# A change to a kernel

A Trainium2 kernel in raw Bass. Each change is traced through the code before it is run; then its result is given, and at the end why.

## The inputs

From the reference program:

~~~python
D_MODEL = 2048
BATCH = 1
SEQ = 256
DEPTH = 1
N_Q_HEADS = 16
N_KV_HEADS = 4
Q_GROUP = N_Q_HEADS // N_KV_HEADS
HEAD_DIM = 128
WINDOW = 128
BLOCK = 128
ATTN_WIDTH = N_Q_HEADS * HEAD_DIM
KV_WIDTH = N_KV_HEADS * HEAD_DIM
SSM_WIDTH = D_MODEL // 2
SSM_GROUP = 16
SSM_GROUPS = SSM_WIDTH // SSM_GROUP
SSM_STATE = 64
DT_MIN = 1e-3
DT_MAX = 1e-1
PEER_HEADS = 8
N_KEYS = 128
N_EXPERTS = N_KEYS * N_KEYS
PEER_QDIM = 256
PEER_HALF = PEER_QDIM // 2
PEER_TOPK = 16
PEER_TOKEN_BLOCK = 128
RMS_EPS = 1e-6
IN_WIDTH = ATTN_WIDTH + 2 * KV_WIDTH + SSM_WIDTH + 2 * D_MODEL
IN_SPLITS = (ATTN_WIDTH, ATTN_WIDTH + KV_WIDTH, ATTN_WIDTH + 2 * KV_WIDTH,
             ATTN_WIDTH + 2 * KV_WIDTH + SSM_WIDTH,
             ATTN_WIDTH + 2 * KV_WIDTH + SSM_WIDTH + D_MODEL)
MIX_WIDTH = D_MODEL
ATTN_WIDTH_2 = MIX_WIDTH // 2
REC_WIDTH = MIX_WIDTH - ATTN_WIDTH_2
N_ATTN_HEADS = 8
V_HEAD_DIM = ATTN_WIDTH_2 // N_ATTN_HEADS
QK_NOPE_DIM = 128
QK_ROPE_DIM = 64
Q_BLOCK = 128
def setup_inputs(seed=0):
    out = dict(first_inputs(seed))
    for name, value in second_inputs(seed + 1).items():
        if name != "x":
            out[name + "_2"] = value
    return out
def setup_inputs(seed=0):
    import zlib
    import numpy as np
    out = dict(_drawn_inputs(seed))
    spreads = {}
    factors = {'mix_norm_g': 3.569,
     'q_norm_g': 6.414,
     'k_norm_g': 6.442,
     'attn_sink': 3.943,
     'ssm_a_re': 64.0,
     'q_norm_g_2': 2.703,
     'k_head_norm_g_2': 2.68,
     'b_rgate_2': 6.192,
     'b_igate_2': 2.901,
     'ffn_norm_g_2': 7.547,
     'ssm_b_re': 2.902,
     'ssm_b_im': 2.893,
     'ssm_c_re': 2.805,
     'ssm_c_im': 2.923,
     'ffn_norm_g': 4.398,
     'conv_b_2': 3.257,
     'attn_out_norm_g_2': 2.903,
     'rec_out_norm_g_2': 2.909}
    for name, (base, spread) in spreads.items():
        noise = np.random.default_rng([zlib.crc32(name.encode()), seed]).standard_normal(out[name].shape)
        drawn = base * np.exp(spread * noise) if base else spread * noise
        out[name] = __import__('jax').numpy.asarray(drawn.astype(out[name].dtype))
    for name, factor in factors.items():
        out[name] = (out[name] * factor).astype(out[name].dtype)
    return out
~~~

## The kernel

This version passes the check below. Parts that the changes do not touch are left out, as marked.

~~~python
from contextlib import ExitStack
import numpy as np
import concourse.bass as bass
from concourse import mybir
F32 = mybir.dt.float32
I32 = mybir.dt.int32
U32 = mybir.dt.uint32
ALU = mybir.AluOpType
ACT = mybir.ActivationFunctionType
AX = mybir.AxisListType.X
ds = bass.ds
P = 128
T = 256
NT = T // P
D = 2048
KD = D // P
SLOTS = 8
SLOT = 2048
# ... lines 19 to 22 left out
HUGE = 1e30
NQ, NKV, HD, WINDOW = 16, 4, 128, 128
GQ = NQ // NKV
SSM_W = 1024
SSM_K = SSM_W // P
# ... lines 28 to 34 stand in the diff
W_C = Q_LORA + KV_LORA + ROPE
# ... lines 36 to 41 left out
R_U, R_QKV, R_GATE, R_GLU, R_AO, R_WO, R_PQ = 0, 1, 4, 8, 10, 12, 14
R_IN2, R_MID, R_WO2, R_PQ2 = 16, 19, 20, 22
# ... lines 44 to 46 left out
class Steps:
    def __init__(self, eng, sem):
        self.eng, self.sem, self.n = eng, sem, 0
    def add(self, ins):
        ins.then_inc(self.sem, 1)
        self.n += 1
        return self.n
    def wait(self, upto=None):
        upto = self.n if upto is None else upto
        if upto:
            self.eng.wait_ge(self.sem, upto)
    def link(self, ins):
        self.add(ins)
        self.wait()
    def clear(self):
# ... lines 62 to 67 stand in the diff
        def sb(name, cols, dt=F32):
            return ctx.enter_context(nc.sbuf_tensor(name, [P, cols], dt))
        def sem(name):
            return ctx.enter_context(nc.semaphore(name))
        wring = sb("wring", SLOTS * SLOT)
        big = sb("big", SLOTS * SLOT)
        xs = sb("xs", NT * D)
# ... lines 75 to 81 stand in the diff
        h = hs[:, :].rearrange("p (t c) -> p t c", t=NT)
        hT = ht[:, :].rearrange("p (k n) -> p k n", k=KD)
# ... lines 84 to 87 left out
        ident = cn[:, 0:128]
        iota_t = cn[:, 128:384]
# ... lines 90 to 93 left out
        sink = cn[:, 562:578]
        nsink = cn[:, 578:594]
        ssm_d = cn[:, 594:602]
        stat = cn[:, 602:634]
# ... lines 98 to 103 stand in the diff
        mb = psum[6:8]
        x_loaded = sem("x_loaded")
        small_loaded = sem("small_loaded")
        wfull = [sem(f"wfull{b}") for b in range(SLOTS)]
        wused = [sem(f"wused{b}") for b in range(SLOTS)]
# ... lines 109 to 113 left out
        h_ready = sem("h_ready")
# ... lines 115 to 161 left out
        sk_evac = sem("key_scores_evacuated")
# ... lines 163 to 172 stand in the diff
        par_ready = sem("par_ready")
# ... lines 174 to 207 left out
        turn_over = sem("turn_over")
        gain = sc[:, 0:D]
        def cut(base, sizes):
            at, res = base, []
            for n in sizes:
                res.append((at, at + n))
                at += n
            return res
# ... lines 216 to 243 left out
        glu_sg = big[:, 14336:15360].rearrange("p (t c) -> p t c", t=NT)
        q_bank, k_bank, pt_bank, o_bank = tb, mb[0], tb[0], tb[1]
        UA = NT * GQ
# ... lines 247 to 258 stand in the diff
        q2 = big[:, 5760:8832].rearrange("p (t h c) -> p t h c", t=NT, h=NH2)
        kv2 = big[:, 8832:12928].rearrange("p (t h c) -> p t h c", t=NT, h=NH2)
        cT = big[:, 12928:14464].rearrange("p (k n) -> p k n", k=6)
        g_cq, g_ckv = big[:, 14464:14976], big[:, 14976:15232]
# ... lines 263 to 265 left out
        rnd = big[:, 15778:15906].rearrange("p (j t c) -> p j t c", j=2, t=NT)
# ... lines 267 to 313 left out
        def _(sp):
# ... lines 315 to 324 left out
            for t in range(NT):
                sp.dma_start(x[:, t, :], a["x"][0, t * P:(t + 1) * P, :]).then_inc(x_loaded, 16)
# ... lines 327 to 331 left out
            with sp.Fori(0, 2) as i:
                for b in range(SLOTS):
                    w = w_ga if b % 4 < 2 else w_gb
                    k = (b % 2) * KS
                    fill(b, w[:, k:k + KS, ds(i * 1024 + (b // 4) * 512, 512)], i + R_GLU)
            with sp.Fori(0, 2) as i:
                fill_round(w_ao, i + R_AO, i * 1024)
            with sp.Fori(0, 2) as i:
# ... lines 340 to 345 stand in the diff
                    lo, hi = ((0, 512), (512, W_C))[g] if r == 0 else (W_C + (2 * r - 2 + g) * 512,
# ... lines 347 to 352 left out
            sp.wait_ge(wused[7], R_MID)
            sp.sem_inc(wfull[7], 16)
            for r, k0 in ((0, 8), (1, 0)):
                for b in range(SLOTS):
                    k = k0 + (b % 2) * KS
# ... lines 358 to 372 stand in the diff
                                      pattern=[[-1, P]], channel_multiplier=1))
            st.link(pool.iota(iota_t, pattern=[[1, T]], base=0, channel_multiplier=0,
                             allow_small_or_imprecise_dtypes=True))
            for half in range(2):
                rows = slice(64 * half, 64 * half + 64)
# ... lines 378 to 383 left out
            st.wait()
            pool.sem_inc(consts_ready, 1)
# ... lines 386 to 397 left out
            pool.sem_inc(dist_ready, 1)
            pool.wait_ge(dist_ready, 2)
            for sign in (1, -1):
# ... lines 401 to 422 stand in the diff
                    np.float32(ROPE_THETA) ** np.float32(-i / np.float32(ROPE // 2)))))
            st.wait()
            pool.sem_inc(inv_ready, 1)
            pool.wait_ge(qk2_msq, 1)
            st.link(pool.memset(causal, 0.0))
            for lo in (0, 2 * P):
                st.link(pool.affine_select(out=causal[:, lo:lo + P], in_=causal[:, lo:lo + P], compare_op=ALU.is_ge,
# ... lines 430 to 437 stand in the diff
                g, per = b // 4, kt // KS
                if b % per == 0 and used is not None:
# ... lines 440 to 442 left out
                for kk in range(KS):
                    k = (b % per) * KS + kk
                    for t in range(NT):
                        mm = pe.matmul(dense_bank[2 * pair + t][:, 0:w_cols], lhs[:, k, t * P:(t + 1) * P],
                                       wslot[:, b, kk * w_cols:(kk + 1) * w_cols], start=(k == 0),
                                       stop=(k == kt - 1))
                mm.then_inc(wused[b], 1)
# ... lines 450 to 608 left out
            def peer_scores(layer, r_pq, b_pq):
# ... lines 610 to 615 left out
                for n in range(4):
                    if n >= 2:
                        pe.wait_ge(keys_evac, 4 * layer + n - 1)
                    for j in range(4):
                        i = n * 4 + j
                        tr = pe.transpose(tb[n % 2][:, j * P:(j + 1) * P], key_n[:, i // 2, i % 2, :], ident)
                    tr.then_inc(keys_t, 1)
                pe.wait_ge(keys_evac, 4 * layer + 4)
                for g in range(2):
                    pe.wait_ge(pair_evac[g], 2 * b_pq + 4)
                for n in range(8):
                    if n >= 2:
                        pe.wait_ge(sk_evac, 8 * layer + n - 1)
                    for j in range(4):
                        t, i = n // 4, (n % 4) * 4 + j
# ... lines 631 to 637 stand in the diff
                for hh in range(NH2):
                    if hh >= 2:
                        pe.wait_ge(gate_act, 2 * (hh - 1))
                    for g in range(2):
                        mm = pe.matmul(mb[hh % 2][:, g * T:(g + 1) * T], w_gates[:, g, hh, :], xcT[:, hh, :],
                                       start=(g == 0), stop=True, skip_group_check=True)
                    mm.then_inc(gate_mm, 1)
            pe.wait_ge(par_loaded, 16 * 7)
            pe.transpose(mb[0][:, 0:80], par_rows, ident[0:80, 0:80]).then_inc(par_t, 1)
# ... lines 647 to 693 left out
            with pe.Fori(0, NH2 // 2) as i2:
# ... lines 695 to 711 left out
                for e in range(2):
# ... lines 713 to 716 left out
                    tr.then_inc(pt2_done, 1)
                for e in range(2):
# ... lines 719 to 721 left out
                    for n, (t, key) in enumerate(((0, 0), (1, 0), (1, 1))):
                        mm = pe.matmul(dense_bank[e][:, t * P:(t + 1) * P], head_v[e][:, key, :],
                                       prob2T[e][:, n * P:(n + 1) * P], start=(n == 0), stop=(n != 1),
                                       skip_group_check=True)
                    mm.then_inc(o2_done, 1)
            for b in (6, 7):
                dense_slot(b, R_WO2, hT[:, 8:16, :], 2 * B_WO2 + 2, kt=8)
            branch_sums(att_sq, 2)
            pe.wait_ge(mixed_ready, 2)
# ... lines 731 to 736 stand in the diff
            def norm_rms(m):
# ... lines 738 to 860 left out
            def peer_head(layer, g, keys, r_pq, gain_after):
# ... lines 862 to 867 left out
                with act.Fori(0, 2) as i:
                    for g in range(2):
                        act.wait_ge(wused[4 * g + 3], i + r_pq + 1)
# ... lines 871 to 874 left out
                for n in range(4):
                    act.wait_ge(keys_t, 4 * layer + n + 1)
                    act.activation(keyT[:, n * 4:(n + 1) * 4, :].rearrange("p j c -> p (j c)"), tb[n % 2][:, :],
                                   ACT.Copy).then_inc(keys_evac, 1)
                for n in range(8):
                    act.wait_ge(sk_done, 8 * layer + n + 1)
                    act.activation(kscore[:, n * 512:(n + 1) * 512], mb[n % 2][:, :], ACT.Copy).then_inc(sk_evac, 1)
            def peer_soft(u, b):
# ... lines 883 to 904 stand in the diff
            act.dma_start(gain, a["mix_norm_g_2"][0].partition_broadcast(P)).then_inc(gain_loaded, 16)
            rows = 0
            for name in ("conv_w_2", "conv_b_2", "b_rgate_2", "b_igate_2", "lru_lambda_2", "attn_out_norm_g_2",
                         "rec_out_norm_g_2"):
                src = (a[name][0].rearrange("j (k p) -> (j k) p", p=P) if name == "conv_w_2"
                       else a[name][0].rearrange("(k p) -> k p", p=P))
                n = src.shape[0]
                act.dma_start(par_rows[rows:rows + n, :], src).then_inc(par_loaded, 16)
# ... lines 913 to 1023 left out
        def _(v):
            st = Steps(v, dve)
            v.sem_inc(bu_used, 2)
            v.sem_inc(de_ready, 2)
            v.sem_inc(y_evac, 1)
# ... lines 1029 to 1036 stand in the diff
                                                   stat[:, t:t + 1]))
                    v.tensor_scalar(stat[:, 2 + t:3 + t], stat[:, t:t + 1], 1.0 / D, EPS, ALU.mult,
                                    ALU.add).then_inc(msq_ready, 1)
                v.wait_ge(gain_loaded, 16 * (m + 1))
                for t in range(NT):
                    v.wait_ge(rms_ready, 2 * m + t + 1)
                    st.link(v.reciprocal(stat[:, 6 + t:7 + t], stat[:, 4 + t:5 + t]))
                    v.scalar_tensor_tensor(h[:, t, :], x[:, t, :], stat[:, 6 + t:7 + t], gain, ALU.mult,
                                           ALU.mult).then_inc(h_ready, 1)
# ... lines 1046 to 1094 left out
            def ssm_tile(k):
# ... lines 1096 to 1117 left out
                for s in range(8):
# ... lines 1119 to 1144 left out
                    st.wait(z3)
# ... lines 1146 to 1150 left out
                kk = ds(k, 1)
                v.scalar_tensor_tensor(yT[:, kk, :].rearrange("p a n -> p (a n)"),
                                       uT[:, kk, :].rearrange("p a n -> p (a n)"), ssm_d[:, kk],
                                       tb[1][:, 0:T], ALU.mult, ALU.add).then_inc(y_evac, 1)
                v.wait_ge(y_evac, k + 2)
                v.sem_inc(turn_over, 1)
# ... lines 1157 to 1162 stand in the diff
            v.scalar_tensor_tensor(dist, dist, -1.0, dist, ALU.mult, ALU.max).then_inc(dist_ready, 1)
# ... lines 1164 to 1167 left out
            st.wait()
# ... lines 1169 to 1228 left out
            with v.Fori(0, 2) as i:
                for g in range(2):
# ... lines 1231 to 1239 left out
                    st.wait()
                v.sem_inc(turn_over, 1)
                st.clear()
            v.sem_inc(merged_ready, 2)
            def add_to_x(r):
                with v.Fori(0, 2) as i:
                    for g in range(2):
                        v.wait_ge(wused[4 * g + 3], i + r + 1)
                        for t in range(NT):
                            xc = x[:, t, ds(i * 1024 + g * 512, 512)]
                            v.tensor_tensor(xc, dense_bank[2 * g + t][:, :], xc, ALU.add).then_inc(pair_evac[g], 1)
            add_to_x(R_WO)
# ... lines 1252 to 1272 stand in the diff
                pos = usub(rPU)
                st.link(v.max(top[:, 0:8], cand))
                st.add(v.max_index(pos[:, 0:8], top[:, 0:8], cand))
                st.link(v.match_replace(sub(rCB), top[:, 0:8], cand, -HUGE))
# ... lines 1277 to 1346 stand in the diff
            norm(2)
# ... lines 1348 to 1353 left out
            st.wait()
# ... lines 1355 to 1535 left out
            v.sem_inc(x_ready, 8)
            norm(3)
            peer_units(1)
def kernel(**inputs):
# ... lines 1540 to 1549 stand in the diff
    got = run_bass_kernel_spmd(nc, [arrays], core_ids=[0]).results
    return np.asarray(got[0]["out0"])
~~~

## The check

Each version is built for the chip and then run in the instruction-level simulator with its race detector on. The run must end, and the outputs must be finite and agree with the reference within bounds. A version can fail by a data race, a semaphore race, a deadlock, NaN or inf, wrong values, a read of memory that it has not written, or a refusal by the build. The simulator fills memory that was never written with NaN and refuses most reads of bytes that still belong to an earlier tile.

## Change 1, to the kernel above

~~~diff
--- before.py
+++ after.py
@@ -28,7 +28,13 @@
 PAIRS = 4
 NKEY, TOPK, PH = 128, 16, 8
 UNITS = NT * PH
-GROUNDS = 2 * TOPK // SLOTS
+TOK_G = P // TOPK
+GRP = P // TOK_G
+RING = 8
+GATHERS = 2 * UNITS * TOPK
+DENSE = 32
+DENSE_E = DENSE * NKEY
+SKIP = 32768
 Q_LORA, KV_LORA, ROPE, NH2 = 512, 256, 64, 8
 NOPE = 128
 QKD = NOPE + ROPE
@@ -62,6 +68,19 @@
         self.wait()
         self.eng.sem_clear(self.sem)
         self.n = 0
+def down_place(u, k):
+    return TOPK + (u - 1) * 2 * TOPK + 2 * k + 1 if u else k
+def up_place(u, g):
+    return TOPK + u * 2 * TOPK + 2 * g if u < UNITS - 1 else GATHERS - TOPK + g
+def quarter_at(n):
+    return min(4 + n * 8 // 7, 4 * DENSE)
+FIRST_UP = 150
+def gate_batch_at(n):
+    if 113 <= n < 129:
+        return n - 113
+    return n - 133 + 16 if 133 <= n < 149 else None
+def up_part_at(n):
+    return min(max(n - FIRST_UP, 0) * 8 // 7, 4 * DENSE)
 def two_blocks(nc, a, out):
     ctx = ExitStack()
     with ctx:
@@ -75,7 +94,7 @@
         hs = sb("hs", NT * D)
         ht = sb("ht", KD * T)
         sc = sb("sc", 7168)
-        cn = sb("cn", 860)
+        cn = sb("cn", 912)
         wslot = wring[:, :].rearrange("p (s c) -> p s c", s=SLOTS)
         gslot = big[:, :].rearrange("p (s c) -> p s c", s=SLOTS)
         x = xs[:, :].rearrange("p (t c) -> p t c", t=NT)
@@ -98,6 +117,10 @@
         iota16 = cn[:, 128:144]
         ones_c = cn[:, 636:637]
         par = cn[:, 640:752]
+        tok_mod = cn[:, 752:760]
+        tok_div = cn[:, 760:776]
+        col_mask = cn[:, 776:904].rearrange("p (r c) -> p r c", r=4)
+        row_a = cn[:, 904:912]
         psum = [ctx.enter_context(nc.psum_tensor(f"bank{i}", [P, 512], F32)) for i in range(8)]
         dense_bank = psum[0:4]
         tb = psum[4:6]
@@ -163,10 +186,30 @@
         topk_v = sem("topk_values")
         topk_e = sem("topk_exp")
         stage_ready = sem("indices_ready")
-        gfull = [sem(f"gfull{b}") for b in range(SLOTS)]
-        gused = [sem(f"gused{b}") for b in range(SLOTS)]
-        gathers_issued = sem("gathers_issued")
+        spread_ready = sem("indices_spread")
+        turned = sem("indices_turned")
+        stage_t_ready = sem("indices_by_row_ready")
+        row_full = [sem(f"row_full{b}") for b in range(RING)]
+        dots_done = sem("expert_dots")
+        up_used = sem("up_rows_used")
         gelu_ready = sem("gelu_ready")
+        wrep_ready = sem("weights_spread")
+        v_done = sem("weights_turned")
+        stat_ready = sem("weight_blocks_ready")
+        acc_used = sem("row_sums_used")
+        sdn_full = [sem(f"dense_down_full{b}") for b in range(2)]
+        sdn_used = sem("dense_down_used")
+        sup_full = [sem(f"dense_up_full{b}") for b in range(2)]
+        sup_used = sem("dense_up_used")
+        dd_evac = sem("dense_down_evacuated")
+        du_evac = sem("dense_up_evacuated")
+        sel_done = sem("selections_transposed")
+        sel_ready = sem("selections_ready")
+        hot_ready = sem("one_hots_ready")
+        gate_done = sem("dense_gates_done")
+        gate_evac = sem("dense_gates_evacuated")
+        x_rows = sem("x_with_gathered_experts")
+        x_dense = sem("x_with_dense_experts")
         out_done = sem("out_done")
         par_loaded = sem("par_loaded")
         par_t = sem("par_transposed")
@@ -247,12 +290,24 @@
         pqT = big[:, 0:4096].rearrange("p (k n) -> p k n", k=KD)
         key_n = big[:, 4096:6144].rearrange("p (h s c) -> p h s c", h=PH, s=2)
         keyT = big[:, 6144:8192].rearrange("p (j c) -> p j c", j=KD)
-        kscore = ht[:, :]
-        (rW1, rW2, rCA, rCB, rO1, rO2, rV, rIF, rTP, rPF, rIS, rAC, rGE, rWT, rGT, rSS) = cut(
-            0, [256, 256, 256, 256, 256, 256, 32, 32, 32, 32, 32, 32, 32, 32, 32, 8])
+        kscore = wring[:, 8192:12288]
+        dense_w = wring[:, 0:DENSE * T].rearrange("p (r n) -> p r n", r=DENSE)
+        sdn = wring[:, 12288:16384].rearrange("p (b c) -> p b c", b=2)
+        sup = wring[:, 12288:16384].rearrange("p (b r c) -> p b r c", b=2, r=4)
+        hot_b = wring[:, 8192:9216].rearrange("p (n c) -> p n c", n=8)
+        hot_a = wring[:, 9216:9216 + 8 * DENSE].rearrange("p (n c) -> p n c", n=8)
+        (rW2, rCA, rCB, rV, rIF, rTP, rPF, rIU, rPU, rP2, rIX, rIM, rGT, rSS, rAC, rGE, rWT, rWR, rDI2, rUI, rGM, rTM,
+         rSL, rBL, rDO) = cut(0, [256, 256, 256, 32, 32, 32, 32, 32, 16, 32, 16, 16, 32, 8, 32, 32, 16, 128, 256, 256,
+                                  256, 768, 768, 1024, 2048])
+        assert rDO[1] <= 7168
         sub = lambda r: sc[:, r[0]:r[1]]
         usub = lambda r: sc[:, r[0]:r[1]].bitcast(U32)
-        rIU, rPU, rP2, rST = cut(3000, [32, 16, 32, 32])
+        d_idx, u_idx, gate_m = usub(rDI2), usub(rUI), sub(rGM)
+        tok_sel = sub(rTM).rearrange("p (t a n) -> p t a n", t=NT, a=3)
+        selT = sub(rSL).rearrange("p (t a n) -> p t a n", t=NT, a=3)
+        w_blocks = sub(rBL).rearrange("p (b g c) -> p b g c", b=2, g=GRP)
+        dot_out = sub(rDO)
+        acc_bank, dense_out, turn_bank, gate_bank = psum[0:4], psum[4:6], psum[6], psum[7]
         c2 = big[:, 0:2 * W_C].rearrange("p (t c) -> p t c", t=NT)
         xrT = big[:, 1664:3712].rearrange("p (k n) -> p k n", k=8)
         ygT = big[:, 3712:5760].rearrange("p (k n) -> p k n", k=8)
@@ -340,6 +395,23 @@
                 fill_round(w_out, i + R_WO, i * 1024)
             with sp.Fori(0, 2) as i:
                 fill_round(w_pq, i + R_PQ, i * 1024)
+            def dense_experts(layer, r_pq, down_t, up_t):
+                for r in range(DENSE):
+                    b, n = r % 2, layer * DENSE + r
+                    if r < 2:
+                        sp.wait_ge(wused[6 + b], r_pq + 2)
+                    else:
+                        sp.wait_ge(sdn_used, n - 1)
+                    sp.dma_start(sdn[:, b, :], down_t[r]).then_inc(sdn_full[b], 16)
+                for m in range(DENSE):
+                    b, n = m % 2, layer * DENSE + m
+                    if m < 2:
+                        sp.wait_ge(sdn_used, (layer + 1) * DENSE)
+                    else:
+                        sp.wait_ge(sup_used, n - 1)
+                    sp.dma_start(sup[:, b].rearrange("p r c -> p (r c)"), up_t[m]).then_inc(sup_full[b], 16)
+                sp.wait_ge(sup_used, DENSE * (layer + 1))
+            dense_experts(0, R_PQ, a["dense_down"], a["dense_up"])
             for r in range(3):
                 for b in range(SLOTS):
                     k, g = (b % 4) * KS, b // 4
@@ -358,15 +430,21 @@
                     fill(b, w_out2[:, k:k + KS, (b // 2) * 512:(b // 2 + 1) * 512], R_WO2 + r)
             with sp.Fori(0, 2) as i:
                 fill_round(w_pq2, i + R_PQ2, i * 1024)
-            for t in range(NT):
-                sp.wait_ge(gused[7], (UNITS + (t + 1) * PH) * GROUNDS + 1)
-                sp.dma_start(out[0, t * P:(t + 1) * P, :], x[:, t, :]).then_inc(out_done, 16)
-            sp.wait_ge(out_done, 16 * NT)
+            dense_experts(1, R_PQ2, a["dense_down_2"], a["dense_up_2"])
+            sp.wait_ge(x_dense, 16)
+            sp.wait_ge(x_rows, 48)
+            sp.dma_start(out[0, 0:P, :], x[:, 0, :]).then_inc(out_done, 16)
+            for j in range(4):
+                sp.wait_ge(x_rows, 48 + 4 * (j + 1))
+                sp.dma_start(out[0, P + 32 * j:P + 32 * j + 32, :],
+                             x[32 * j:32 * j + 32, 1, :]).then_inc(out_done, 16)
+            sp.wait_ge(out_done, 16 * 5)
         @block.gpsimd
         def _(pool):
             st = Steps(pool, pls)
             st.add(pool.memset(ident, 0.0))
             st.add(pool.memset(cn[:, 384:546], 0.0))
+            st.add(pool.memset(big[:, 16128:16384], 0.0))
             st.add(pool.memset(ones_c, 1.0))
             st.wait()
             st.add(pool.affine_select(out=ident, in_=ident, compare_op=ALU.not_equal, fill=1.0, base=0,
@@ -401,22 +479,40 @@
                 st.link(pool.affine_select(out=dist, in_=dist, compare_op=ALU.is_ge, fill=HUGE, base=WINDOW,
                                            pattern=[[-sign * P, NT], [sign, T]], channel_multiplier=-sign))
             pool.sem_inc(dist_ready, 1)
-            def gathers(unit0, down, up):
-                for b in range(2):
-                    pool.wait_ge(stage_ready, unit0 + b + 1)
-                    for kk in range(2 * TOPK):
-                        slot, j = kk % SLOTS, kk % TOPK
-                        pool.wait_ge(gused[slot], (unit0 + b) * GROUNDS + kk // SLOTS + 1)
-                        pool.sem_inc(gathers_issued, 1)
-                        table = down if kk < TOPK else up
-                        pool.indirect_dma_start(
-                            out=gslot[:, slot, :], out_offset=None, in_=table[0],
-                            in_offset=bass.IndirectOffsetOnAxis(
-                                ap=usub(rST)[:, b * TOPK + j:b * TOPK + j + 1], axis=0),
-                        ).then_inc(gfull[slot], 16)
+            def slot_free(layer, m):
+                m -= RING
+                if m < 0:
+                    return
+                if m < TOPK:
+                    pool.wait_ge(dots_done, layer * UNITS * TOPK + m + 1)
+                elif m >= GATHERS - TOPK:
+                    pool.wait_ge(up_used, layer * UNITS * GRP + m - (GATHERS - TOPK) + (UNITS - 1) * GRP + 1)
+                elif (m - TOPK) % 2 == 0:
+                    pool.wait_ge(up_used, layer * UNITS * GRP + (m - TOPK) // 2 + 1)
+                else:
+                    pool.wait_ge(dots_done, layer * UNITS * TOPK + TOPK + (m - TOPK) // 2 + 1)
+            def fetch(layer, m, table, index):
+                slot_free(layer, m)
+                pool.indirect_dma_start(
+                    out=gslot[:, m % RING, :], out_offset=None, in_=table[0],
+                    in_offset=bass.IndirectOffsetOnAxis(ap=index, axis=0),
+                    bounds_check=NKEY * NKEY - 1, oob_is_err=False).then_inc(row_full[m % RING], 16)
+            def gathers(layer, down, up):
+                base = layer * UNITS
+                for u in range(UNITS + 1):
+                    for k in range(TOPK):
+                        if u:
+                            if k == 0:
+                                pool.wait_ge(stage_t_ready, base + u)
+                            i = (u - 1) * GRP + k
+                            fetch(layer, up_place(u - 1, k), up, u_idx[:, i:i + 1])
+                        if u < UNITS:
+                            if k == 0:
+                                pool.wait_ge(stage_ready, base + u + 1)
+                            i = u * TOPK + k
+                            fetch(layer, down_place(u, k), down, d_idx[:, i:i + 1])
             pool.wait_ge(sk_evac, 8)
-            with pool.Fori(0, UNITS // 2) as i:
-                gathers(i * 2, a["peer_down"], a["peer_up"])
+            gathers(0, a["peer_down"], a["peer_up"])
             pool.wait_ge(x_ready, 16)
             for i in range(ROPE // 2):
                 st.add(pool.memset(inv_freq[:, i:i + 1], float(
@@ -430,8 +526,7 @@
                                            fill=-HUGE, base=0, pattern=[[-1, P]], channel_multiplier=1))
             pool.sem_inc(causal_ready, 1)
             pool.wait_ge(sk_evac, 16)
-            with pool.Fori(0, UNITS // 2) as i:
-                gathers(i * 2 + UNITS, a["peer_u_2"], a["peer_v_2"])
+            gathers(1, a["peer_u_2"], a["peer_v_2"])
         @block.tensor
         def _(pe):
             def dense_slot(b, r, lhs, used, kt=KD, w_cols=512):
@@ -631,7 +726,92 @@
                         mm = pe.matmul(mb[n % 2][:, j * P:(j + 1) * P], pqT[:, i, t * P:(t + 1) * P],
                                        keyT[:, i, :], start=True, stop=True)
                     mm.then_inc(sk_done, 1)
+            def down_quarter(layer, i):
+                r, part = divmod(i, 4)
+                bank = dense_out[r // 2 % 2]
+                if part == 0:
+                    pe.wait_ge(sdn_full[r % 2], 16 * (layer * (DENSE // 2) + r // 2 + 1))
+                    if r % 2 == 0 and r >= 4:
+                        pe.wait_ge(dd_evac, layer * (DENSE // 2) + r // 2 - 1)
+                for k in range(4 * part, 4 * part + 4):
+                    mm = pe.matmul(bank[:, (r % 2) * T:(r % 2 + 1) * T], sdn[:, r % 2, k * P:(k + 1) * P], hT[:, k, :],
+                                   start=(k == 0), stop=(k == KD - 1), skip_group_check=True)
+                if part == 3:
+                    mm.then_inc(sdn_used, 1)
+            def up_part(layer, i):
+                c, r = divmod(i, DENSE)
+                m = i // 4
+                if i == 0:
+                    pe.wait_ge(dd_evac, (layer + 1) * (DENSE // 2))
+                    pe.wait_ge(gate_evac, (layer + 1) * GRP)
+                if r == 0 and c:
+                    pe.wait_ge(du_evac, 8 * layer + 2 * c)
+                if r % 4 == 0:
+                    pe.wait_ge(sup_full[m % 2], 16 * (layer * (DENSE // 2) + m // 2 + 1))
+                for t in range(NT):
+                    mm = pe.matmul(dense_out[t][:, :], dense_w[:, r, t * P:(t + 1) * P], sup[:, m % 2, r % 4, :],
+                                   start=(r == 0), stop=(r == DENSE - 1))
+                if r % 4 == 3:
+                    mm.then_inc(sup_used, 1)
+            def turn_indices(n):
+                pe.wait_ge(spread_ready, n + 1)
+                pe.matmul(turn_bank[:, 0:GRP], sub(rCA)[:, 0:P], tok_div, start=True, stop=True).then_inc(turned, 1)
+            def turn_weights(n):
+                pe.wait_ge(wrep_ready, n + 1)
+                pe.matmul(turn_bank[:, GRP:2 * GRP], sub(rWR), tok_div, start=True, stop=True).then_inc(v_done, 1)
+            def turn_selections(layer, t):
+                pe.wait_ge(stage_t_ready, layer * UNITS + (t + 1) * PH)
+                for j in range(3):
+                    tr = pe.transpose(gate_bank[:, j * P:(j + 1) * P], tok_sel[:, t, j, :], ident)
+                tr.then_inc(sel_done, 1)
+            def dense_gates(layer, hb):
+                n = layer * 2 * GRP + hb
+                pe.wait_ge(hot_ready, n + 1)
+                if hb % GRP == 0:
+                    pe.wait_ge(sel_ready, layer * NT + hb // GRP + 1)
+                if n and n % 2 == 0:
+                    pe.wait_ge(gate_evac, n // 2)
+                for j in range(8):
+                    c = (hb % 2 * 8 + j) * DENSE
+                    mm = pe.matmul(gate_bank[:, c:c + DENSE], hot_b[:, j, :], hot_a[:, j, :], start=True, stop=True)
+                mm.then_inc(gate_done, 1)
+            def row_sums(layer, u, g):
+                m, j = up_place(u, g), g // 4
+                if g == 0:
+                    pe.wait_ge(stat_ready, layer * UNITS + u + 1)
+                if u == PH and g % 4 == 0:
+                    pe.wait_ge(acc_used, 32 * layer + 4 * (j + 1))
+                pe.wait_ge(row_full[m % RING], 16 * (layer * (GATHERS // RING) + m // RING + 1))
+                for q in range(4):
+                    mm = pe.matmul(acc_bank[j][32 * q:32 * q + 32, :], w_blocks[:, u % 2, g, :],
+                                   gslot[:, m % RING, q * 512:(q + 1) * 512], start=(u % PH == 0 and g % 4 == 0),
+                                   stop=(u % PH == PH - 1 and g % 4 == 3), skip_group_check=True)
+                mm.then_inc(up_used, 1)
+            def expert_products(layer):
+                base = layer * UNITS
+                pe.wait_ge(sk_evac, 8 * (layer + 1))
+                for i in range(quarter_at(0)):
+                    down_quarter(layer, i)
+                turn_indices(base)
+                for u in range(UNITS + 1):
+                    for g in range(GRP):
+                        n = u * GRP + g
+                        if u and g == 0:
+                            turn_weights(base + u - 1)
+                        if gate_batch_at(n) is not None:
+                            dense_gates(layer, gate_batch_at(n))
+                        if g % 8 == 7 and 2 * u + 1 + g // 8 < UNITS:
+                            turn_indices(base + 2 * u + 1 + g // 8)
+                        if n in (98, 131):
+                            turn_selections(layer, int(n == 131))
+                        if u:
+                            row_sums(layer, u - 1, g)
+                        for i in range(quarter_at(n), quarter_at(n + 1)):
+                            down_quarter(layer, i)
+                        for i in range(up_part_at(n), up_part_at(n + 1)):
+                            up_part(layer, i)
             peer_scores(0, R_PQ, B_PQ)
+            expert_products(0)
             def lru_gates():
                 pe.wait_ge(gates_loaded, 32)
                 pe.wait_ge(xc_ready, 1)
@@ -731,6 +911,7 @@
             for b in range(SLOTS):
                 dense_slot(b, R_WO2 + 1, hT, 2 * B_WO2 + 4 + (b // 4) * 2, kt=8)
             peer_scores(1, R_PQ2, B_PQ2)
+            expert_products(1)
         @block.scalar
         def _(act):
             st = Steps(act, acs)
@@ -883,22 +1064,25 @@
                 act.wait_ge(topk_v, u + 1)
                 act.activation(sub(rGT)[:, b * TOPK:(b + 1) * TOPK], sub(rTP)[:, b * TOPK:(b + 1) * TOPK], ACT.Exp,
                                bias=sub(rSS)[:, b:b + 1], accum_out=sub(rSS)[:, 2 + b:3 + b]).then_inc(topk_e, 1)
-            def peer_gelu(u, b):
-                act.wait_ge(gused[7], u * GROUNDS + 3)
+            def dense_gelu(layer, p):
+                act.wait_ge(sdn_used, layer * DENSE + 2 * p + 2)
+                act.activation(dense_w[:, 2 * p:2 * p + 2, :].rearrange("p r n -> p (r n)"), dense_out[p % 2][:, :],
+                               ACT.Gelu).then_inc(dd_evac, 1)
+            def row_gelu(n, b):
+                act.wait_ge(dots_done, (n + 1) * TOPK)
                 act.activation(sub(rGE)[:, b * TOPK:(b + 1) * TOPK], sub(rAC)[:, b * TOPK:(b + 1) * TOPK],
                                ACT.Gelu).then_inc(gelu_ready, 1)
             def peer_units(layer):
                 base = layer * UNITS
                 peer_soft(base, 0)
-                with act.Fori(0, UNITS // 2 - 1) as i:
-                    peer_gelu(i * 2 + base, 0)
-                    peer_soft(i * 2 + base + 1, 1)
-                    peer_gelu(i * 2 + base + 1, 1)
-                    peer_soft(i * 2 + base + 2, 0)
-                last = base + UNITS - 2
-                peer_gelu(last, 0)
-                peer_soft(last + 1, 1)
-                peer_gelu(last + 1, 1)
+                for u in range(UNITS):
+                    for k in range(TOPK):
+                        n, ahead = u * TOPK + k, 2 * u + 1 + k // 8
+                        if k % 8 == 4 and ahead < UNITS:
+                            peer_soft(base + ahead, ahead % 2)
+                        for p in range(max(quarter_at(n - 2), 0) // 8, max(quarter_at(n - 1), 0) // 8):
+                            dense_gelu(layer, p)
+                    row_gelu(base + u, u % 2)
             peer_head(0, a["ffn_norm_g"][0], (a["peer_sub_keys_1"][0], a["peer_sub_keys_2"][0]), R_PQ, 8)
             peer_units(0)
             act.wait_ge(x_ready, 16)
@@ -1029,8 +1213,6 @@
             v.sem_inc(nmax_ready, 2)
             v.sem_inc(o_evac, 2)
             v.sem_inc(glu_used, 2)
-            for b in range(SLOTS):
-                v.sem_inc(gused[b], 1)
             def norm(m):
                 for t in range(NT):
                     st.link(v.tensor_tensor_reduce(h[:, t, :], x[:, t, :], x[:, t, :], 1.0, 0.0, ALU.mult, ALU.add,
@@ -1157,6 +1339,13 @@
                 st.clear()
             st.clear()
             v.wait_ge(consts_ready, 1)
+            st.add(v.tensor_reduce(tok_mod, ident.rearrange("p (g i) -> p i g", i=TOK_G), AX, ALU.add))
+            st.add(v.tensor_reduce(tok_div, ident.rearrange("p (g i) -> p g i", i=TOK_G), AX, ALU.add))
+            st.add(v.tensor_reduce(row_a, ident.rearrange("p (i k) -> p i k", k=TOPK), AX, ALU.add))
+            st.link(v.memset(cn[:, 776:904], 0.0))
+            for r in range(4):
+                st.add(v.tensor_copy(col_mask[:, r, TOK_G * r:TOK_G * (r + 1)], row_a))
+            st.clear()
             with v.Fori(0, SSM_K) as k:
                 ssm_tile(k)
             v.wait_ge(dist_ready, 1)
@@ -1252,21 +1441,19 @@
             for g in range(2):
                 v.wait_ge(pair_evac[g], 2 * B_PQ)
             v.sem_inc(x_ready, 8)
-            def choose(unit, b, base):
-                w1, w2 = sub(rW1), sub(rW2)
+            def choose_keys(u, s):
+                val, iu = sub(rV), usub(rIU)
+                src, alt = kscore[:, u * 256 + s * P:u * 256 + (s + 1) * P], sub(rW2)[:, s * P:(s + 1) * P]
+                c = 16 * s
+                st.link(v.max(val[:, c:c + 8], src))
+                st.add(v.max_index(iu[:, c:c + 8], val[:, c:c + 8], src))
+                st.link(v.match_replace(alt, val[:, c:c + 8], src, -HUGE))
+                st.link(v.max(val[:, c + 8:c + 16], alt))
+                st.link(v.max_index(iu[:, c + 8:c + 16], val[:, c + 8:c + 16], alt))
+            def choose_pairs(u):
                 val, cand = sub(rV), sub(rCA)
-                iu = usub(rIU)
-                st.link(v.tensor_copy(w1, kscore[:, ds((unit - base) * 256, 256)]))
-                for s in range(2):
-                    src, alt = w1[:, s * P:(s + 1) * P], w2[:, s * P:(s + 1) * P]
-                    c = 16 * s
-                    st.link(v.max(val[:, c:c + 8], src))
-                    st.add(v.max_index(iu[:, c:c + 8], val[:, c:c + 8], src))
-                    st.link(v.match_replace(alt, val[:, c:c + 8], src, -HUGE))
-                    st.link(v.max(val[:, c + 8:c + 16], alt))
-                    st.add(v.max_index(iu[:, c + 8:c + 16], val[:, c + 8:c + 16], alt))
+                b = u % 2
                 c3 = cand.rearrange("p (a b) -> p a b", a=TOPK)
-                st.wait()
                 st.link(v.tensor_tensor(c3, val[:, 0:16].unsqueeze(2).broadcast_to([P, 16, 16]),
                                         val[:, 16:32].unsqueeze(1).broadcast_to([P, 16, 16]), ALU.add))
                 top = sub(rTP)[:, b * TOPK:(b + 1) * TOPK]
@@ -1277,70 +1464,151 @@
                 st.link(v.max(top[:, 8:16], sub(rCB)))
                 v.tensor_scalar(sub(rSS)[:, b:b + 1], top[:, 0:1], -1.0, None, ALU.mult).then_inc(topk_v, 1)
                 st.link(v.max_index(pos[:, 8:16], top[:, 8:16], sub(rCB)))
-                p2 = usub(rP2)
+            def decode(unit, u):
+                b, t, hd = u % 2, u // PH, u % PH
+                iu, p2, pos = usub(rIU), usub(rP2), usub(rPU)
+                cols = slice(hd * TOPK, (hd + 1) * TOPK)
+                mine = slice(u * TOPK, (u + 1) * TOPK)
                 st.add(v.tensor_scalar(p2[:, 0:16], pos, 4, None, ALU.logical_shift_right))
                 st.add(v.tensor_scalar(p2[:, 16:32], pos, 15, None, ALU.bitwise_and))
                 st.link(v.tensor_copy(sub(rIF), iu))
                 st.link(v.tensor_copy(sub(rPF), p2))
                 for s in range(2):
-                    hot = sub((rO1, rO2)[s]).rearrange("p (a b) -> p a b", a=TOPK)
+                    hot = sub((rW2, rCB)[s]).rearrange("p (a b) -> p a b", a=TOPK)
                     st.link(v.tensor_tensor(
                         hot, sub(rPF)[:, 16 * s:16 * s + 16].unsqueeze(2).broadcast_to([P, 16, 16]),
                         iota16.unsqueeze(1).broadcast_to([P, 16, 16]), ALU.is_equal))
                     st.link(v.tensor_tensor(
                         hot, hot, sub(rIF)[:, 16 * s:16 * s + 16].unsqueeze(1).broadcast_to([P, 16, 16]), ALU.mult))
-                    st.link(v.tensor_reduce(sub(rIS)[:, 16 * s:16 * s + 16], hot, AX, ALU.add))
-                v.scalar_tensor_tensor(usub(rST)[:, b * TOPK:(b + 1) * TOPK], sub(rIS)[:, 0:16], float(NKEY),
-                                       sub(rIS)[:, 16:32], ALU.mult, ALU.add).then_inc(stage_ready, 1)
+                    st.link(v.tensor_reduce(tok_sel[:, t, s, cols], hot, AX, ALU.add))
+                st.link(v.scalar_tensor_tensor(sub(rIX), tok_sel[:, t, 0, cols], float(NKEY), tok_sel[:, t, 1, cols],
+                                               ALU.mult, ALU.add))
+                st.link(v.tensor_scalar(sub(rIM), sub(rIX), float(DENSE_E), float(SKIP), ALU.is_lt, ALU.mult))
+                st.link(v.tensor_tensor(sub(rIM), sub(rIM), sub(rIX), ALU.add))
+                v.tensor_copy(d_idx[:, mine], sub(rIM)).then_inc(stage_ready, 1)
+                v.tensor_tensor(sub(rCA)[:, 0:P].rearrange("p (i k) -> p i k", i=TOK_G),
+                                sub(rIM).unsqueeze(1).broadcast_to([P, TOK_G, TOPK]),
+                                tok_mod.unsqueeze(2).broadcast_to([P, TOK_G, TOPK]),
+                                ALU.mult).then_inc(spread_ready, 1)
                 v.wait_ge(topk_e, unit + 1)
                 st.link(v.reciprocal(sub(rSS)[:, 4 + b:5 + b], sub(rSS)[:, 2 + b:3 + b]))
-                gt = sub(rGT)[:, b * TOPK:(b + 1) * TOPK]
-                st.link(v.tensor_scalar(gt, gt, sub(rSS)[:, 4 + b:5 + b], None, ALU.mult))
-            def unit_down(unit, b, t):
-                for kk in range(TOPK):
-                    slot = kk % SLOTS
-                    v.wait_ge(gfull[slot], (unit * GROUNDS + kk // SLOTS) * 16 + 16)
-                    v.tensor_tensor_reduce(gslot[:, slot, :], gslot[:, slot, :], h[:, t, :], 1.0, 0.0, ALU.mult,
-                                           ALU.add, sub(rAC)[:, b * TOPK + kk:b * TOPK + kk + 1]
-                                           ).then_inc(gused[slot], 1)
-            def unit_up(unit, b, t):
-                v.wait_ge(gelu_ready, unit + 1)
-                wt = sub(rWT)[:, b * TOPK:(b + 1) * TOPK]
-                st.link(v.tensor_tensor(wt, sub(rGT)[:, b * TOPK:(b + 1) * TOPK],
+                gate = tok_sel[:, t, 2, cols]
+                st.link(v.tensor_scalar(gate, sub(rGT)[:, b * TOPK:(b + 1) * TOPK], sub(rSS)[:, 4 + b:5 + b], None,
+                                        ALU.mult))
+                st.link(v.scalar_tensor_tensor(gate_m[:, mine], sub(rIX), float(DENSE_E), gate, ALU.is_ge, ALU.mult))
+            def collect(unit, u):
+                v.wait_ge(turned, unit + 1)
+                v.tensor_copy(u_idx[:, u * GRP:(u + 1) * GRP], turn_bank[:, 0:GRP]).then_inc(stage_t_ready, 1)
+            def row_dot(layer, u, k):
+                m, n = down_place(u, k), (layer * UNITS + u) * TOPK + k
+                if n:
+                    v.wait_ge(dots_done, n)
+                v.wait_ge(row_full[m % RING], 16 * (layer * (GATHERS // RING) + m // RING + 1))
+                i = u % 2 * TOPK + k
+                v.tensor_tensor_reduce(dot_out, gslot[:, m % RING, :], h[:, u // PH, :], 1.0, 0.0, ALU.mult, ALU.add,
+                                       sub(rAC)[:, i:i + 1]).then_inc(dots_done, 1)
+            def spread_weights(n, u):
+                b = u % 2
+                v.wait_ge(gelu_ready, n + 1)
+                st.link(v.tensor_tensor(sub(rWT), gate_m[:, u * TOPK:(u + 1) * TOPK],
                                         sub(rGE)[:, b * TOPK:(b + 1) * TOPK], ALU.mult))
-                for kk in range(TOPK):
-                    slot = kk % SLOTS
-                    rnd = unit * GROUNDS + 2 + kk // SLOTS
-                    v.wait_ge(gfull[slot], rnd * 16 + 16)
-                    if kk:
-                        prev = (kk - 1) % SLOTS
-                        v.wait_ge(gused[prev], unit * GROUNDS + 2 + (kk - 1) // SLOTS + 2)
-                    v.scalar_tensor_tensor(x[:, t, :], gslot[:, slot, :], wt[:, kk:kk + 1], x[:, t, :], ALU.mult,
-                                           ALU.add).then_inc(gused[slot], 1)
-                v.wait_ge(gused[SLOTS - 1], unit * GROUNDS + 5)
-                v.sem_inc(turn_over, 1)
+                v.tensor_tensor(sub(rWR).rearrange("p (i k) -> p i k", i=TOK_G),
+                                sub(rWT).unsqueeze(1).broadcast_to([P, TOK_G, TOPK]),
+                                tok_mod.unsqueeze(2).broadcast_to([P, TOK_G, TOPK]),
+                                ALU.mult).then_inc(wrep_ready, 1)
+            def weight_blocks(n, u):
+                if n >= 2:
+                    v.wait_ge(up_used, (n - 1) * GRP)
+                v.wait_ge(v_done, n + 1)
+                v.tensor_tensor(
+                    w_blocks[:, u % 2].rearrange("p (q r) c -> p q r c", q=4),
+                    turn_bank[:, GRP:2 * GRP].rearrange("p (q r) -> p q r", q=4).unsqueeze(3)
+                    .broadcast_to([P, 4, 4, 32]),
+                    col_mask.unsqueeze(1).broadcast_to([P, 4, 4, 32]), ALU.mult).then_inc(stat_ready, 1)
+            def add_row_sums(layer, t, j):
+                rows = slice(32 * j, 32 * j + 32)
+                v.wait_ge(up_used, (layer * UNITS + t * PH + PH - 1) * GRP + 4 * j + 4)
+                for q in range(4):
+                    xc = x[rows, t, q * 512:(q + 1) * 512]
+                    v.tensor_tensor(xc, acc_bank[j][32 * q:32 * q + 32, :], xc, ALU.add).then_inc(acc_used, 1)
+                v.wait_ge(acc_used, 4 * (layer * 8 + t * 4 + j + 1))
+                v.sem_inc(x_rows, 4)
+            def add_dense(layer, c):
+                v.wait_ge(sup_used, layer * DENSE + (c + 1) * (DENSE // 4))
+                for t in range(NT):
+                    xc = x[:, t, c * 512:(c + 1) * 512]
+                    v.tensor_tensor(xc, dense_out[t][:, :], xc, ALU.add).then_inc(du_evac, 1)
+                v.wait_ge(du_evac, 8 * layer + 2 * c + 2)
+                v.sem_inc(x_dense, 2)
+            def take_selections(layer, t):
+                v.wait_ge(sel_done, layer * NT + t + 1)
+                v.tensor_copy(selT[:, t].rearrange("p a n -> p (a n)"), gate_bank[:, 0:3 * P]).then_inc(sel_ready, 1)
+            def one_hots(layer, hb):
+                n = layer * 2 * GRP + hb
+                t, c = hb // GRP, hb % GRP * 8
+                i1, i2, gate = (selT[:, t, j, c:c + 8].unsqueeze(2) for j in range(3))
+                v.wait_ge(sel_ready, layer * NT + t + 1)
+                if n:
+                    v.wait_ge(gate_done, n)
+                st.add(v.tensor_tensor(hot_a, i1.broadcast_to([P, 8, DENSE]),
+                                       iota_t[:, 0:DENSE].unsqueeze(1).broadcast_to([P, 8, DENSE]), ALU.is_equal))
+                st.link(v.tensor_tensor(hot_b, i2.broadcast_to([P, 8, P]),
+                                        iota_t[:, 0:P].unsqueeze(1).broadcast_to([P, 8, P]), ALU.is_equal))
+                v.tensor_tensor(hot_a, hot_a, gate.broadcast_to([P, 8, DENSE]), ALU.mult).then_inc(hot_ready, 1)
+            def take_gates(layer, b):
+                v.wait_ge(gate_done, 2 * (layer * GRP + b + 1))
+                if b == 0:
+                    v.wait_ge(dd_evac, (layer + 1) * (DENSE // 2))
+                w = dense_w[:, :, b * 16:(b + 1) * 16].rearrange("p r n -> p n r")
+                v.tensor_tensor(w, gate_bank[:, 0:16 * DENSE].rearrange("p (n r) -> p n r", r=DENSE), w,
+                                ALU.mult).then_inc(gate_evac, 1)
             def peer_units(layer):
                 base = layer * UNITS
                 v.wait_ge(sk_evac, 8 * layer + 1)
-                choose(base, 0, base)
+                v.wait_ge(h_ready, 4 * (layer + 1))
+                choose_keys(0, 0)
+                choose_keys(0, 1)
+                choose_pairs(0)
+                decode(base, 0)
+                collect(base, 0)
                 v.wait_ge(sk_evac, 8 * (layer + 1))
-                st.clear()
-                for t in range(NT):
-                    pairs = PH // 2 - (t == NT - 1)
-                    first = base + t * PH
-                    with v.Fori(0, pairs) as i:
-                        for b in range(2):
-                            unit = i * 2 + (first + b)
-                            unit_down(unit, b, t)
-                            choose(unit + 1, 1 - b, base)
-                            unit_up(unit, b, t)
-                        st.clear()
-                last = base + UNITS - 2
-                unit_down(last, 0, NT - 1)
-                choose(last + 1, 1, base)
-                unit_up(last, 0, NT - 1)
-                unit_down(last + 1, 1, NT - 1)
-                unit_up(last + 1, 1, NT - 1)
+                for u in range(UNITS + 1):
+                    for k in range(TOPK):
+                        n = u * TOPK + k
+                        if u < UNITS:
+                            row_dot(layer, u, k)
+                        if u and k == 0:
+                            weight_blocks(base + u - 1, u - 1)
+                        ahead, part = 2 * u + 1 + k // 8, k % 8
+                        if ahead < UNITS:
+                            if part in (0, 2):
+                                choose_keys(ahead, part // 2)
+                            elif part == 4:
+                                choose_pairs(ahead)
+                            elif part == 6:
+                                decode(base + ahead, ahead)
+                        if part == 0 and n and ahead - 1 < UNITS:
+                            collect(base + ahead - 1, ahead - 1)
+                        if n in (99, 132):
+                            take_selections(layer, int(n == 132))
+                        hb = gate_batch_at(n - 1)
+                        if hb is not None and hb % 2:
+                            take_gates(layer, hb // 2)
+                        if gate_batch_at(n) is not None:
+                            one_hots(layer, gate_batch_at(n))
+                        if u in (PH, UNITS) and k % 4 == 0 and k:
+                            add_row_sums(layer, u // PH - 1, k // 4 - 1)
+                        if u == PH + 1 and k == 0:
+                            add_row_sums(layer, 0, 3)
+                        for c in range(4):
+                            if up_part_at(n - 1) < DENSE * (c + 1) <= up_part_at(n):
+                                add_dense(layer, c)
+                    if u < UNITS:
+                        spread_weights(base + u, u)
+                    st.clear()
+                add_row_sums(layer, 1, 3)
+                v.wait_ge(x_rows, 32 * (layer + 1))
+                v.wait_ge(x_dense, 8 * (layer + 1))
             norm(1)
             peer_units(0)
             v.sem_inc(x_ready, 8)
@@ -1540,10 +1808,17 @@
     import concourse.bacc as _bacc
     from concourse.bass_utils import run_bass_kernel_spmd
     nc = _bacc.Bacc("TRN2", target_bir_lowering=False, num_devices=1)
-    arrays = {"in_" + name: np.asarray(value) for name, value in inputs.items()}
+    given = {name: np.asarray(value) for name, value in inputs.items()}
+    for tail, down, up in (("", "peer_down", "peer_up"), ("_2", "peer_u_2", "peer_v_2")):
+        d, u = (given[name][0, :DENSE_E] for name in (down, up))
+        given["dense_down" + tail] = np.ascontiguousarray(
+            d.reshape(DENSE, NKEY, KD, P).transpose(0, 3, 2, 1)).reshape(DENSE, P, D)
+        given["dense_up" + tail] = np.ascontiguousarray(
+            u.reshape(DENSE // 4, 4, NKEY, 4, 512).transpose(3, 0, 2, 1, 4)).reshape(DENSE, P, D)
+    arrays = {"in_" + name: value for name, value in given.items()}
     ins = {name: nc.dram_tensor("in_" + name, arrays["in_" + name].shape,
                                 mybir.dt.from_np(arrays["in_" + name].dtype), kind="ExternalInput").ap()
-           for name in inputs}
+           for name in given}
     y = nc.dram_tensor("out0", (1, T, D), F32, kind="ExternalOutput").ap()
     two_blocks(nc, ins, y)
     nc.compile()
~~~

### Trace

1. The diff by hunk.
 - Constants: `TOK_G`=8, `GRP`=16, `RING`=8, `GATHERS`=512, `DENSE`=32, `SKIP`=32768. Schedule functions: `down_place`, `up_place`, `quarter_at`, `gate_batch_at`, `up_part_at`.
 - `cn` grows from 860 to 912 columns, adding `tok_mod`, `tok_div`, `col_mask`, `row_a`.
 - `gfull`/`gused` are replaced by `row_full`, `dots_done`, `up_used`, `gate_evac`, `sel_done` and others.
 - `kscore` moves to `wring[8192:12288]`; `dense_w`, `sdn`, `sup`, `hot_a`, `hot_b` also sit in `wring`. `sc` is recut. PSUM: `acc_bank` 0-3, `dense_out` 4-5, `turn_bank` 6, `gate_bank` 7.
 - Sync queue: `dense_experts` and new output waits.
 - Pool: a memset of `big[16128:16384]`, and ring gathers with `bounds_check`.
 - PE: `expert_products`. Scalar: `dense_gelu`, `row_gelu`. Vector: split choosing, dots, block weights, gates, additions. Host: repacked tables.

2. Space. Words per partition: 16384+16384+4096+4096+4096+7168+912 = 53136, so 212,544 bytes. The Trainium skill's SBUF page gives 224−16, about 208 KiB, or about 212,800 bytes; a few hundred bytes remain. The `sc` cut has 25 names and 25 sizes, ending at 6632 ≤ 7168. This fits.

3. Is the gather ring consistent? Issue order is m = 0..15, then up 16+2k and down 17+2k alternately; u=15 ends at 495, and the last ups are 496..511. It ascends, so `row_full[m % RING]` at 16·(64·layer+m//8+1) counts correctly. `slot_free` at m=48 looks at 40 = up(0,12), wanting `up_used` ≥ 13, which `row_sums(0,12)` supplies. At m=511 it looks at 503 and wants 15·16+8 = 248, also right. One gather per slot is in flight.

4. Do skipped rows read NaN? Experts below 4096 get 32768 added, above the bound 16383, so the slot keeps its old bytes. The memset covers the last 256 columns; earlier writers of some other columns are left out. With finite old bytes, `gate_m` is 0 there and the products vanish. Nothing printed contradicts this.

5. Weight ring. `sdn` r waits `sdn_used` ≥ n−1, so r−2 is consumed. `sup` m<2 waits for all 32 down tiles. `wused[6+b]` ≥ `r_pq`+2 frees slots 6 and 7. `kscore` in slots 4 and 5 is written after `sk_done`, behind the PE's projection matmuls. Later fills follow `sup_used` ≥ 32, itself behind `gate_evac`. Closed.

6. `turn_bank`: can PE write it under a Vector read? `turn_weights(u-1)` at g=0 waits `wrep_ready`; Vector waits `v_done` in `weight_blocks` before `collect(2u)`. `turn_indices(2u+1)` waits `spread_ready` from a decode after that collect, and PE has already met `stat_ready`. Vector is a strict FIFO by the PSUM page. `choose_pairs` rewrites `rCA` only after `collect` has waited `turned`. Closed.

7. `acc_bank`: unit 8 restarts each group with `start` after `acc_used` ≥ 4(j+1). j=0 comes from Vector u=8,k=4 and j=3 from u=9,k=0, both before PE needs them. Output rows 32q give separate quadrants. `x_rows` reaches 32 per layer, so the final waits 48, 52..64 match. `w_blocks` reuse waits `up_used` ≥ (n−1)·16, which covers unit n−2. Closed.

8. `dense_out`: from r=4, even r waits `dd_evac`; `up_part(0)` waits all 16, and each column chunk waits `du_evac` 2c. `take_gates` first waits 16 `dd_evac`. Closed.

9. `gate_bank`, first use. `turn_selections(0)` at n=98 comes after `sk_evac` ≥ 8. `take_selections` copies 0:384 and increments `sel_ready`; `dense_gates(0)` at n=113 waits `sel_ready` ≥ 1. Batch pairs alternate halves of the bank, and even batches wait `gate_evac`: hb=14 at n=127 waits 7. The first half closes.

10. `gate_bank`, handover to the second half. PE n=128 issues `dense_gates(15)`. Vector takes that pair with `take_gates(layer, 7)`, called where `gate_batch_at(n - 1)` is 15, so n=129, after `row_dot(8,1)`. It reads `gate_bank[:, 0:512]` and raises `gate_evac` to 8. At n=131 PE runs `turn_selections(layer, 1)`, transposing into `gate_bank[:, 0:384]`. What orders this write after that read?

11. Its own wait is `stage_t_ready` ≥ base+16. `collect` of unit 15 runs where `ahead`−1=15, u=7,k=8, Vector n=120. That is nine steps before the read, so the wait does not help.

12. Could other PE waits at n=128..130 carry the order? `hot_ready` 16 comes from `one_hots(15)` at Vector n=128, before the read. `stat_ready` for unit 7 comes from `weight_blocks` at n=128,k=0, also before. `row_sums(7,1)` and `(7,2)` wait `row_full` for m=242 and 244. Pool issues 244 after 243, whose slot check on 235 wants `dots_done` ≥ 16+109+1 = 126, unit 7 dot 13, Vector n=125; 244's own check on 236 wants `up_used` ≥ 111, PE work. None reaches n=129. `quarter_at` is already 128 by n=109, so no `dd_evac` wait is left. The `acc_used` wait starts at PE u=9.

13. `gate_evac` ≥ 8 is first waited in `dense_gates(16)` at n=133, after the transposes; `up_part(0)` is later still. So PE's write to bank 7 and Vector's read of bank 7 are unordered. If PE leads, gate batch 7 is overwritten before it is read; if they overlap, the Trainium skill's PSUM page makes a TensorE write against a VectorE read of one bank and quadrant a collision.

14. Remaining places: scalar `rGT`, `rAC`, `rGE` pairs are held by `topk_e`, `gelu_ready` and Vector order. The reload of `gain` over `d_idx` follows `x_ready`, after all rows landed. `add_row_sums` has one SBUF input. No earlier fault appears.

15. Forecast: the missing order between `take_gates(layer, 7)` and the second `turn_selections` exists in both layers on every schedule, since no semaphore path connects them. A detector that follows semaphores should report it in layer 0, as a data race on bank 7. A detector that requires actual overlap could miss it if Vector runs ahead.

Verdict before the run: it fails with a data race (chance of passing: 13 in 100).

### Result

The version failed with a data race.

~~~text
PsumBankConflict: PSUM bank conflict (core 0): PE WRITE(bank7) and the earlier DVE READ(bank7) both use PSUM bank 7, partitions 0-31, and nothing orders them: the earlier instruction is DVE instruction #2160 and engine PE is only synchronized with DVE instructions through #2157.
Prior Instruction I-17209 : DVE TensorTensor wait:S[dense_gates_done]>=16 out=[dt.float32@wring_set+112:[[16384, 128], [1, 16], [256, 32]]] in=[dt.float32@bank7_set:[[512, 128], [1, 512]], dt.float32@wring_set+112:[[16384, 128], [1, 16], [256, 32]]] op=AluOpType.mult  update:S[dense_gates_evacuated]++1
Current Instruction I-8391 :  PE Matmult wait:S[indices_by_row_ready]>=16 out=[dt.float32@bank7_set:[[512, 128], [1, 128]]] in=[dt.float32@cn_set:[[912, 128], [1, 128]], dt.float32@sc_set+2408:[[7168, 128], [1, 128]]] start_tensor_calc=True stop_tensor_calc=True is_transpose=True tile_size=(128, 128) tile_position=(0, 0) 
~~~

## Trying a fix

Step 13 already found this fault. DVE #2160, which waits for `gate_done` 16, is `take_gates(layer, 7)`; PE, known only through #2157, writes bank 7 in `turn_selections(0, 1)` after `stage_t_ready` 16. The transposes need `gate_evac` 8 in layer 0 and 24 in layer 1.

~~~diff
--- before.py
+++ after.py
@@ -762,4 +762,6 @@
             def turn_selections(layer, t):
                 pe.wait_ge(stage_t_ready, layer * UNITS + (t + 1) * PH)
+                if t:
+                    pe.wait_ge(gate_evac, layer * GRP + GRP // 2)
                 for j in range(3):
                     tr = pe.transpose(gate_bank[:, j * P:(j + 1) * P], tok_sel[:, t, j, :], ident)
~~~

The eighth `gate_evac` increment of a layer comes from `take_gates(layer, 7)`, so bank 7 has been read before the transposes. Vector reaches that read at n=129 and needs PE only up to `dense_gates` 15 at n=128; the gathers up to m=243 need `up_used` 110, from PE n=125. No cycle results, and no space changes. Bank 6 and banks 0 to 5 recount as ordered. The remaining risk is a second fault in left-out lines or in the values. Chance of passing: 77 in 100.

The patched version passed the check.

The run confirms that the wait for `gate_evac` 8 closes the reported gap and that nothing deadlocks; the patched version was not run on a chip. It cures the fault, and adds only that order. The one overlap given up is that `row_sums(layer, 7, 3)` and `row_sums(layer, 7, 4)` can no longer run ahead of the read; `dense_gates` batch 16 waited for the same count already. The printed code shows no other place to mend.

## Why change 1 failed

The rule that decides the case is that two engines' accesses to one PSUM bank and quadrant need an order between them. It is in both the message and the Trainium skill's PSUM page. Before the change the expert units put nothing on PE: bank 7 served there only as `mb[1]` for the key scores, whose reuse `sk_evac` orders, so no such handover existed. A chip could be harmed: by that page overlap is a collision with wrong data, and by the code an early PE overwrites unread gates. A chip was not run.

The trace in hindsight. The trace's forecast was right, and steps 10 to 13 decided it; their numbers recount. Step 9 is false in "Batch pairs alternate halves of the bank": single batches alternate, columns 0:256 for even and 256:512 for odd, and a pair fills all 512. The result settles step 15's doubt whether the detector would need actual overlap: it reports missing order. The same gap in layer 1 follows from the code; no run showed it, since the failing run stopped in layer 0. Step 4 rested on left-out writers of the gather slots; the patched version ran with the same memset and met no NaN.

To carry over. When one PSUM bank is handed between two uses, such as gate products and transposed selections, check that the new write is ordered after the last read of the old contents in the same quadrants, either by a wait on that read's semaphore or through a chain of other waits. A wait for the writer's own inputs is enough only if it carries that order.
